# A change to a kernel

A Trainium2 kernel in Tile for eight cores. Each change is traced through the code before it is run; then its result is given, and at the end why.

## The inputs

From the reference program:

~~~python
D_MODEL = 1024
BATCH = 1
SEQ = 256
DEPTH = 2
N_A_LAYERS = DEPTH // 2
N_B_LAYERS = DEPTH - N_A_LAYERS
HEAD_DIM = 64
N_HEADS = D_MODEL // HEAD_DIM
DECAY_LORA = 64
AAA_LORA = 64
GATE_LORA = 160
N_SHIFT_MIX = 6
GN_EPS = 64e-5
RMS_EPS = 1e-6
SB_BLOCK = 128
N_GROUPS = 4
EXPERTS_PER_GROUP = 4
N_EXPERTS = N_GROUPS * EXPERTS_PER_GROUP
TOP_K_INNER = 2
D_EXPERT = 256
kernel_name = "yoco_rwkv7_stickbreak_hmoe"
_drawn_inputs = setup_float32
def setup_float32(seed: int = 0) -> dict:
    key = jax.random.key(0)
    ks = iter(jax.random.split(key, 48))
    C, H, N = D_MODEL, N_HEADS, HEAD_DIM
    nA, nB = N_A_LAYERS, N_B_LAYERS
    G, E, NE, F = N_GROUPS, EXPERTS_PER_GROUP, N_EXPERTS, D_EXPERT
    def nrm(shape, scale):
        return jax.random.normal(next(ks), shape, jnp.float32) * scale
    def unif(shape, lo, hi):
        return jax.random.uniform(next(ks), shape, jnp.float32, lo, hi)
    return {
        "x": nrm((BATCH, SEQ, C), 1.0),
        "norm_mix": 1.0 + nrm((DEPTH, C), 0.02),
        "norm_ffn": 1.0 + nrm((DEPTH, C), 0.02),
        "norm_kv": 1.0 + nrm((C,), 0.02),
        "norm_final": 1.0 + nrm((C,), 0.02),
        "rw_mix": unif((nA, N_SHIFT_MIX, C), 0.0, 1.0),
        "rw_w_rkv": nrm((nA, 3, C, C), C ** -0.5),
        "rw_w0": unif((nA, C), -5.0, -1.0),
        "rw_w1": nrm((nA, C, DECAY_LORA), C ** -0.5),
        "rw_w2": nrm((nA, DECAY_LORA, C), 0.1 * DECAY_LORA ** -0.5),
        "rw_a0": nrm((nA, C), 0.1),
        "rw_a1": nrm((nA, C, AAA_LORA), C ** -0.5),
        "rw_a2": nrm((nA, AAA_LORA, C), 0.1 * AAA_LORA ** -0.5),
        "rw_g1": nrm((nA, C, GATE_LORA), C ** -0.5),
        "rw_g2": nrm((nA, GATE_LORA, C), GATE_LORA ** -0.5),
        "rw_k_k": 0.85 + nrm((nA, C), 0.05),
        "rw_k_a": 1.0 + nrm((nA, C), 0.05),
        "rw_r_k": nrm((nA, H, N), 0.1),
        "rw_lnx_w": 1.0 + nrm((nA, C), 0.02),
        "rw_lnx_b": nrm((nA, C), 0.02),
        "rw_w_out": nrm((nA, C, C), C ** -0.5),
        "w_kv": nrm((C, 2 * C), C ** -0.5),
        "sb_w_q": nrm((nB, C, C), C ** -0.5),
        "sb_w_out": nrm((nB, C, C), C ** -0.5),
        "moe_w_group": nrm((DEPTH, C, G), C ** -0.5),
        "moe_b_group": nrm((DEPTH, G), 0.01),
        "moe_w_inner": nrm((DEPTH, C, G, E), C ** -0.5),
        "moe_b_inner": nrm((DEPTH, G, E), 0.01),
        "moe_w_gate": nrm((DEPTH, NE, C, F), C ** -0.5),
        "moe_w_up": nrm((DEPTH, NE, C, F), C ** -0.5),
        "moe_w_down": nrm((DEPTH, NE, F, C), F ** -0.5),
    }
def setup_float32(seed=0):
    import zlib
    import numpy as np
    out = dict(_drawn_inputs(seed))
    spreads = {}
    factors = {'norm_kv': 3.517,
     'norm_final': 8.281,
     'rw_w1': 6.683,
     'rw_w2': 6.596,
     'rw_lnx_w': 2.965,
     'rw_lnx_b': 2.845,
     'moe_b_group': 3.046,
     'moe_b_inner': 7.629}
    for name, (base, spread) in spreads.items():
        noise = np.random.default_rng([zlib.crc32(name.encode()), seed]).standard_normal(out[name].shape)
        drawn = base * np.exp(spread * noise) if base else spread * noise
        out[name] = __import__('jax').numpy.asarray(drawn.astype(out[name].dtype))
    for name, factor in factors.items():
        out[name] = (out[name] * factor).astype(out[name].dtype)
    return out
def setup_inputs():
    return {k: jnp.asarray(v).astype(jnp.bfloat16) for k, v in setup_float32(0).items()}
~~~

## The kernel

This version passes the check below. Parts that the changes do not touch are left out, as marked.

~~~python
import math
import numpy as np
import ml_dtypes
import concourse.bass as bass
from concourse import mybir
BF = mybir.dt.bfloat16
F32 = mybir.dt.float32
U8 = mybir.dt.uint8
HF = mybir.dt.float16
AF = mybir.ActivationFunctionType
OP = mybir.AluOpType
AX = mybir.AxisListType
ET = mybir.EngineType
# ... lines 14 to 17 left out
TAB_L = "natural_log_exp_and_others"
# ... lines 19 to 38 left out
def kernel(tc, ins, outs):
    nc = tc.nc
    act, dve, pool, pe, sp = nc.scalar, nc.vector, nc.gpsimd, nc.tensor, nc.sync
# ... lines 42 to 48 stand in the diff
            return cur[0].tile(shape, dt, name=name)
        def PS(dt=F32):
            return psp.tile([128, 512 if dt == F32 else 1024], dt, name="bank", tag="bank")
        act.preload_act_table_set(TAB_L)
# ... lines 53 to 57 left out
        packs = {
            "ident": eye, "bdh": blk, "bd64": blk / 64, "ones1k": np.full((128, 128), 1.0 / 1024),
# ... lines 60 to 68 left out
        cb_np = np.concatenate([np.asarray(v, np.float32) for v in packs.values()], axis=1).astype(ml_dtypes.bfloat16)
        ch_np = np.concatenate([eye, eye - blk / 64], axis=1).astype(np.float16)
# ... lines 71 to 77 stand in the diff
        d_cu, d_cf = nc.inline_tensor(cu_np, "cpack_u"), nc.inline_tensor(cf_np, "cpack_f")
        x = ins["x"]
        xt = rw.tile([128, 2, 1024], BF, name="xt")
        for t in range(2):
            sp.dma_start(out=xt[:, t, :], in_=x[0, t * 128:(t + 1) * 128, :])
        mixv = T([128, 6, 8], "mixv")
        act.dma_start(out=mixv[:], in_=ins["rw_mix"][0].rearrange("m (p j) -> p m j", j=8))
        cf = T([128, 32], "cf", F32)
        act.dma_start(out=cf[:], in_=d_cf[:])
        gmix = T([128, 2, 8], "gmix")
        act.dma_start(out=gmix[:], in_=ins["norm_mix"].rearrange("l (p j) -> p l j", j=8))
        ch = T([128, 256], "ch", HF)
        sp.dma_start(out=ch[:], in_=d_ch[:])
        w1 = rw.tile([128, 8, 64], BF, name="w1")
        a1 = rw.tile([128, 8, 64], BF, name="a1")
        g1 = rw.tile([128, 8, 160], BF, name="g1")
        wrkv = rw.tile([128, 3, 8, 128], BF, name="wrkv")
        def load_rkv(n):
            sp.dma_start(out=wrkv[:, n], in_=ins["rw_w_rkv"][0, n].rearrange("(p j) n -> p j n", j=8))
        sp.dma_start(out=w1[:], in_=ins["rw_w1"][0].rearrange("(p j) n -> p j n", j=8))
        sp.dma_start(out=a1[:], in_=ins["rw_a1"][0].rearrange("(p j) n -> p j n", j=8))
# ... lines 99 to 101 left out
        sp.dma_start(out=wa2[0:64, :], in_=ins["rw_w2"][0])
        sp.dma_start(out=wa2[64:128, :], in_=ins["rw_a2"][0])
        cv = T([128, 8], "cv")
        for i, n in enumerate(["rw_w0", "rw_a0", "rw_k_k", "rw_k_a"]):
            pool.dma_start(out=cv[:, i:i + 1], in_=ins[n].rearrange("o c -> c o"))
        cbt = T([128, off], "cbt")
        sp.dma_start(out=cbt[:], in_=d_cb[:])
        load_rkv(2)
        cut = T([128, 5 * 128], "cut", U8)
        sp.dma_start(out=cut[:], in_=d_cu[:])
        sp.dma_start(out=g1[:], in_=ins["rw_g1"][0].rearrange("(p j) n -> p j n", j=8))
        g2a = T([128, 128], "g2a")
        g2b = T([32, 128], "g2b")
        sp.dma_start(out=g2a[:], in_=ins["rw_g2"][0, 0:128, :])
        sp.dma_start(out=g2b[:], in_=ins["rw_g2"][0, 128:160, :])
        for i, n in enumerate(["rw_lnx_w", "rw_lnx_b"]):
            sp.dma_start(out=cv[:, 4 + i:5 + i], in_=ins[n].rearrange("o c -> c o"))
        sp.dma_start(out=cv[:, 6:7], in_=ins["rw_r_k"].rearrange("o h (c u) -> (o h c) u", u=1))
        xo = T([32, 1024], "xo")
        sp.dma_start(out=xo[:], in_=x[0, bass.ds(pid * 32, 32), :])
        gffn = T([128, 2, 8], "gffn")
        sp.dma_start(out=gffn[:], in_=ins["norm_ffn"].rearrange("l (p j) -> p l j", j=8))
        wo = [T([128, 8, 1024], "wo0"), T([128, 8, 1024], "wo1")]
        sp.dma_start(out=wo[0][:], in_=ins["rw_w_out"][0].rearrange("(r p) c -> p r c", p=128))
        wg_ = T([128, 2, 32], "wg_")
        wi_ = T([128, 2, 32], "wi_")
        sp.dma_start(out=wg_[:], in_=ins["moe_w_group"].rearrange("l (p j) g -> p l (j g)", j=8))
        sp.dma_start(out=wi_[:], in_=ins["moe_w_inner"].rearrange("l (p j) o e -> p l (j o e)", j=8))
        brow = T([1, 2, 8], "brow")
        sp.dma_start(out=brow[:, :, 0:4], in_=ins["moe_b_group"].rearrange("(o l) g -> o l g", o=1))
        sp.dma_start(out=brow[:, :, 4:8], in_=ins["moe_b_inner"].rearrange("l o e -> o l e"))
# ... lines 133 to 136 left out
        wdn = T([128, 2, 4, 1024], "wdn")
# ... lines 138 to 140 left out
        def load_moe(l):
            for e in range(4):
                sp.dma_start(out=wgate[:, l, e], in_=ins["moe_w_gate"][l, e].rearrange("(p j) f -> p j f", j=8))
                sp.dma_start(out=wup[:, l, e], in_=ins["moe_w_up"][l, e].rearrange("(p j) f -> p j f", j=8))
            sp.dma_start(out=wdn[:, l], in_=ins["moe_w_down"][l].rearrange("e f c -> f e c"))
        load_moe(0)
        sp.dma_start(out=gkv[:], in_=ins["norm_kv"].rearrange("(p j) -> p j", j=8))
        sp.dma_start(out=gfin[:], in_=ins["norm_final"].rearrange("(p j) -> p j", j=8))
        sp.dma_start(out=wq[:], in_=ins["sb_w_q"][0].rearrange("(p j) n -> p j n", j=8))
# ... lines 150 to 157 stand in the diff
        ident, bdh, bd64, ones1k = C("ident"), C("bdh"), C("bd64"), C("ones1k")
        ntri, mbias = C("ntri"), C("mbias")
        identh, cmat = ch[:, 0:128], ch[:, 128:256]
        m3 = cut[:, 256:640].rearrange("p (a s) -> p a s", a=3)
        mab = cut[:, 0:256].rearrange("p (a s) -> p a s", a=2)
        eps_rms, eps_gn = cf[:, 0:1], cf[:, 1:2]
        id8 = cf[0:8, 20:28]
        warm = T([128, 512], "warm")
        dve.memset(warm[:], 1.0)
# ... lines 167 to 172 left out
        def v2(ap):
            return ap.rearrange("p (t s) -> p t s", t=2)
# ... lines 175 to 180 stand in the diff
        pool.memset(hsel[:], 0.0)
        pool.memset(hsel[0:64, 0:1], 1.0)
        pool.memset(hsel[64:128, 1:2], 1.0)
# ... lines 184 to 206 stand in the diff
                                     accum_out=md[:, t:t + 1])
# ... lines 208 to 248 stand in the diff
        dve.tensor_copy(cvf[:, 0:4], cv[:, 0:4])
        dve.tensor_scalar(cvf[:, 7:10], cvf[:, 0:3], 0.5, None, OP.mult)
        dve.tensor_scalar(cvf[:, 3:4], cvf[:, 3:4], 0.5, None, OP.mult)
        dve.tensor_scalar(cvf[:, 10:11], cvf[:, 3:4], -1.0, 1.0, OP.mult, OP.add)
        kk_, lw_, lb_, rk_ = cvf[:, 2:3], cvf[:, 4:5], cvf[:, 5:6], cvf[:, 6:7]
        def mm_hn(out, w):
            return [lambda j=j: pe.matmul(out, lhsT=w[:, j], rhs=hn[:, j, :], start=(j == 0), stop=False, skip_group_check=True) for j in range(8)]
        def mm_xx(out, w):
            return [lambda j=j: pe.matmul(out, lhsT=w[:, j], rhs=xx[:, j, :], start=False, stop=(j == 7), skip_group_check=True) for j in range(8)]
        def run(l, n=None):
            for _ in range(len(l) if n is None else min(n, len(l))):
                l.pop(0)()
        def flat(ap):
            return ap.rearrange("p j m c -> p j (m c)")
        pwa, pk, pr = PS(), PS(), PS()
        run(mm_hn(pwa[:, 0:256], flat(wa1[:])))
        run(mm_hn(pk[:, 0:256], wrkv[:, 1]))
        run(mm_xx(pwa[:, 0:256], flat(wa1q[:])))
        twa = T([128, 256], "twa")
        act.activation(twa[0:64, :], pwa[0:64, 0:256], AF.Tanh)
        dve.tensor_copy(twa[64:128, :], pwa[64:128, 0:256])
        mk_ = mm_xx(pk[:, 0:256], wrq[:, 1])
        run(mk_, 4)
        pza, pzb = PS(), PS()
        pe.matmul(pza[:, 0:256], lhsT=wa2[0:64, :], rhs=twa[0:64, :], start=True, stop=True)
        pe.matmul(pzb[:, 0:256], lhsT=wa2[64:128, :], rhs=twa[64:128, :], start=True, stop=True)
# ... lines 275 to 355 stand in the diff
            b = pMr[t][h] = PS()
            pe.matmul(b[:, 0:128], lhsT=BT[hs, t, :], rhs=AR[hs, t, 1, :], start=True, stop=True)
# ... lines 358 to 386 stand in the diff
                    for h in range(2):
                        pe.matmul(Wt_(t, h), lhsT=ident, rhs=ident, start=False, stop=True, skip_group_check=True)
# ... lines 389 to 486 stand in the diff
            with tc.collective(replica_groups=G8, shared_outs=[o for o, _ in parts], sems=len(parts)) as cc:
                incs = [cc.remote_dma_broadcast_einops(o, i, remote_sem=s, **kw) for s, (o, i) in zip(cc.sems, parts)]
                for s, inc, (o, _) in zip(cc.sems, incs, parts):
                    cc.wait_inc(s, inc, acquire=[o])
        oh8 = T([128, 8], "oh8", F32)
        dve.tensor_copy(oh8[:], cf[:, bass.ds(4 + 7 - pid, 8)])
# ... lines 493 to 495 left out
        pool.tensor_copy(wr[:, :, :, 4:8], wi_[:].rearrange("p l (j g) -> p l j g", g=4))
        def out_proj(src, w, hprev, name):
# ... lines 498 to 514 stand in the diff
            else:
                hg = h
# ... lines 517 to 522 stand in the diff
            z = T([128, 8, 32], "z" + name, dt)
            dve.tensor_tensor(z[:], hg[:], rstd[:].unsqueeze(1).to_broadcast([128, 8, 32]), OP.mult)
            return z
        def gather(z, name):
            za = [T([128, 8, 4, 32], "za%d%s" % (i, name), HF) for i in range(2)]
# ... lines 528 to 530 left out
        def moe(l, za, h, name):
            act.preload_act_table_set(TAB_E)
            lg = T([128, 2, 12], "lg" + name, F32)
            pool.memset(lg[:], -1e30)
            gu = [PS()]
            def gateup(e, js):
                for i, w in enumerate([wgate, wup]):
                    for j in js:
# ... lines 539 to 545 stand in the diff
                pe.matmul(plt[0:8, 0:256], lhsT=wr[:, l, j, :], rhs=za(j), start=False, stop=(j == 7))
            gateup(0, range(4, 8))
            lgt = T([8, 256], "lgt" + name, F32)
            act.copy(lgt[:], plt[0:8, 0:256])
            plg = PS()
            for t in range(2):
                pe.transpose(plg[:, t * 8:(t + 1) * 8], lgt[:, t * 128:(t + 1) * 128], id8)
            gu.append(PS())
            gateup(1, range(8))
            dve.tensor_copy(lg[:, :, 0:8], plg[:, 0:16].rearrange("p (t g) -> p t g", t=2))
            gmax = T([128, 2, 1], "gmax" + name, F32)
            dve.tensor_reduce(gmax[:], lg[:, :, 0:4], axis=AX.X, op=OP.max)
            m8 = T([128, 2, 8], "m8" + name, F32)
            for t in range(2):
                dve.max(m8[:, t, :], lg[:, t, 4:12])
            d = T([128, 2, 8], "d" + name, F32)
            dve.tensor_tensor(d[:, :, 0:4], lg[:, :, 0:4], gmax[:].to_broadcast([128, 2, 4]), OP.subtract)
            dve.tensor_tensor(d[:, :, 4:8], lg[:, :, 4:8], m8[:, :, 0:1].to_broadcast([128, 2, 4]), OP.subtract)
            ee = T([128, 2, 8], "ee" + name, F32)
            act.activation(ee[:], d[:], AF.Exp)
            mk = T([128, 2, 4], "mk" + name, F32)
            dve.tensor_tensor(mk[:], lg[:, :, 4:8], m8[:, :, 1:2].to_broadcast([128, 2, 4]), OP.is_ge)
            gl = T([128, 2, 4], "gl" + name, F32)
            dve.tensor_tensor(gl[:], d[:, :, 0:4], ohg.unsqueeze(1).to_broadcast([128, 2, 4]), OP.mult)
            go = T([128, 2, 1], "go" + name, F32)
            dve.tensor_reduce(go[:], gl[:], axis=AX.X, op=OP.add)
# ... lines 572 to 575 left out
            dve.tensor_reduce(s2[:], ee[:].rearrange("p t (a g) -> p t a g", a=2), axis=AX.X, op=OP.add)
# ... lines 577 to 581 left out
            dve.tensor_tensor(gate[:], ee[:, :, 4:8], den[:].to_broadcast([128, 2, 4]), OP.mult)
# ... lines 583 to 588 stand in the diff
                act.activation(th[e][:], b[:, 0:256], AF.Tanh, scale=0.5)
                s1[e] = mp.tile([128, 256], BF, name="s1", tag="s1", bufs=2)
                dve.scalar_tensor_tensor(s1[e][:], th[e][:], 1.0, b[:, 0:256], OP.add, OP.mult)
            def gated(e):
                ug = mp.tile([128, 256], BF, name="ug", tag="ug", bufs=2)
                dve.tensor_tensor(ug[:], gu[e][:, 256:512], gb[:, e, :], OP.mult)
# ... lines 595 to 600 stand in the diff
                    e = e2 * 2 + ee_
                    for t in range(2):
                        pe.matmul(pgb[:, ee_ * 256 + t * 128:ee_ * 256 + (t + 1) * 128],
                                  lhsT=gate[:, t, e:e + 1].to_broadcast([128, 128]), rhs=ident, start=True, stop=True)
# ... lines 605 to 647 stand in the diff
        za1 = gather(z1, "g0")
        h2 = moe(0, za1, h1, "m0")
        wqs = T([128, 8, 128], "wqs", HF)
        wks = T([128, 8, 128], "wks", HF)
        wvs = T([128, 8, 128], "wvs", HF)
        for o_, w_, g_ in ((wqs, wq, gmix[:, 1, :]), (wks, wk, gkv[:]), (wvs, wv, gkv[:])):
            pool.tensor_tensor(o_[:], w_[:], g_.unsqueeze(2).to_broadcast([128, 8, 128]), OP.mult)
        z2 = rms(h2, None, "r1")
# ... lines 656 to 662 stand in the diff
                    pe.matmul(b[:, 0:256], lhsT=w[:, j, :], rhs=za2(j), start=(j == 0), stop=(j == 7))
        act.activation(qk[:, 0, :], bq[:, 0:256], AF.Copy, scale=0.125)
        dve.tensor_copy(qk[:, 1, :], bk[:, 0:256])
        def scores(b, h, last):
            hs = slice(64 * h, 64 * h + 64)
            pe.matmul(b[:, 0:256], lhsT=qk[hs, 1, 0:128], rhs=qk[hs, 0, :], start=True, stop=False, skip_group_check=True)
            pe.matmul(b[:, 0:128], lhsT=ident, rhs=mbias, start=False, stop=last, skip_group_check=True)
            pe.matmul(b[:, 256:384], lhsT=qk[hs, 1, 128:256], rhs=qk[hs, 0, 128:256], start=False, stop=False, skip_group_check=True)
            pe.matmul(b[:, 256:384], lhsT=ident, rhs=mbias, start=False, stop=last, skip_group_check=True)
        b1 = [PS(), PS()]
# ... lines 673 to 676 left out
        b2 = [PS(), PS()]
# ... lines 678 to 682 left out
        u = T([128, 2, 384], "u", HF)
        at = T([128, 2, 384], "at", HF)
        for h in range(2):
            dve.tensor_scalar(ab[:, h], b1[h][:, 0:384], 40.0, None, OP.min)
        for h in range(2):
            act.activation(ex[:, h], ab[:, h], AF.Exp)
            act.activation(ln[:, h], ex[:, h], AF.Ln, bias=1.0)
        for h in range(2):
            dve.tensor_tensor(u[:, h], b1[h][:, 0:384], ln[:, h], OP.max)
        vt2 = T([128, 256], "vt2", HF)
# ... lines 693 to 706 left out
        for h in range(2):
            hs = slice(64 * h, 64 * h + 64)
# ... lines 709 to 727 left out
        sp.dma_start(out=outs[0][0].rearrange("(r p) c -> p r c", p=32), in_=fa[:])
        mp.release()
~~~

## The check

Each version is built for the chip and then run in the instruction-level simulator with its race detector on. The run must end, and the outputs must be finite and agree with the reference within bounds. A version can fail by a data race, a semaphore race, a deadlock, NaN or inf, wrong values, a read of memory that it has not written, or a refusal by the build. The simulator fills memory that was never written with NaN and refuses most reads of bytes that still belong to an earlier tile. Tile gives a tile its slot at its first write; tiles of one tag take their slots in the order in which the code first writes them, while other ready work may be reordered; a deadlock over slots is found when the kernel is built.

## Change 1, to the kernel above

~~~diff
--- before.py
+++ after.py
@@ -42,7 +42,7 @@
     pid = nc.partition_id()
     C0 = 0.5 * math.exp(-0.5)
     with tc.sbuf_pool(name="sb", bufs=1) as sb, tc.psum_pool(name="ps", bufs=8) as psp, \
-            tc.manual_schedule(engines={ET.Activation, ET.PE, ET.DVE}):
+            tc.manual_schedule(engines={ET.Activation, ET.PE, ET.DVE, ET.SP}):
         rw = tc.alloc_tile_pool(name="rw", bufs=1)
         cur = [sb]
         def T(shape, name, dt=BF):
@@ -71,7 +71,7 @@
         mlt_, mle_ = (P < Fq), (P <= Fq)
         cu_np = np.concatenate([mlt_, mlt_, mle_, mlt_, mle_], axis=1).astype(np.uint8)
         cf_np = np.zeros((128, 32), np.float32)
-        cf_np[:, 0:4] = [1e-6, 64e-5, 0.0, 0.0]
+        cf_np[:, 0:4] = [1e-6, 64e-5, C0, -C0]
         cf_np[:, 4 + 6:4 + 8] = 1.0
         cf_np[0:8, 20:28] = np.eye(8)
         d_cb, d_ch = nc.inline_tensor(cb_np, "cpack_b"), nc.inline_tensor(ch_np, "cpack_h")
@@ -150,8 +150,6 @@
         wkvr = ins["w_kv"].rearrange("(p j) n -> p j n", j=8)
         sp.dma_start(out=wk[:], in_=wkvr[:, :, bass.ds(pid * 128, 128)])
         sp.dma_start(out=wv[:], in_=wkvr[:, :, bass.ds(pid * 128 + 1024, 128)])
-        sp.dma_start(out=wo[1][:], in_=ins["sb_w_out"][0].rearrange("(r p) c -> p r c", p=128))
-        load_moe(1)
         def C(n):
             o, w = where[n]
             return cbt[:, o:o + w]
@@ -175,6 +173,8 @@
         cur[0] = rw
         cz = T([128, 2, 132], "cz", F32)
         pool.memset(cz[:], 0.0)
+        identf = T([128, 128], "identf", F32)
+        pool.tensor_copy(identf[:], identh)
         mhalf = T([128, 4], "mhalf", F32)
         pool.memset(mhalf[:], -0.5)
         hsel = T([128, 2], "hsel")
@@ -184,23 +184,31 @@
         S1 = T([128, 128], "S1")
         pool.memset(S1[:], 0.0)
         MMab = T([128, 2, 2, 128], "MMab")
-        pool.memset(MMab[:], 0.0)
+        dve.memset(MMab[:], 0.0)
         MMr = T([128, 2, 2, 3, 128], "MMr")
         pool.memset(MMr[:], 0.0)
         Zs = {}
         for m in LV:
             Zs[m] = T([128, 2, 2, 128], "Z%d" % m)
-            pool.memset(Zs[m][:], 0.0)
+            if m in (1, 2):
+                dve.memset(Zs[m][:], 0.0)
+            elif m in (4, 8):
+                act.activation(Zs[m][:].rearrange("p t h s -> p (t h s)"), warm[:], AF.Copy, scale=0.0)
+            else:
+                pool.memset(Zs[m][:], 0.0)
         def dummy(bank, n, k=512):
             for _ in range(n):
                 pe.matmul(bank[:, 0:k], lhsT=warm[:, 0:128], rhs=warm[:, 0:k], start=True, stop=True)
-        bt = [PS() for _ in range(4)]
-        dummy(bt[0], 11)
+        bt = [PS(HF) for _ in range(2)]
+        wb = PS()
+        dummy(wb, 11)
         ms = T([128, 2], "ms", F32)
         md = T([128, 2], "md", F32)
         scr = T([128, 2, 1024], "scr")
         rs = T([128, 2], "rs", F32)
         diag = T([128, 2, 128], "diag", HF)
+        gmf = T([128, 2, 8], "gmf", F32)
+        mixf = T([128, 6, 8], "mixf", F32)
         for t in range(2):
             act.activation(scr[:, t, 0:512], xt[:, t, 0:512], AF.Square, scale=1.0 / 32, accum_out=ms[:, t:t + 1])
             dve.scalar_tensor_tensor(scr[:, t, 512:1024], xt[:, t, 512:1024], 1.0 / 1024, xt[:, t, 512:1024], OP.mult, OP.mult,
@@ -208,41 +216,39 @@
             dve.scalar_tensor_tensor(md[:, t:t + 1], ms[:, t:t + 1], 1e-6, md[:, t:t + 1], OP.add, OP.add)
             act.activation(rs[:, t:t + 1], md[:, t:t + 1], AF.Ln)
             act.activation(rs[:, t:t + 1], rs[:, t:t + 1], AF.Exp, scale=-0.5)
-            if t == 0:
-                mixf = T([128, 6, 8], "mixf", F32)
-                gmf = T([128, 2, 8], "gmf", F32)
+            if t == 1:
+                dve.tensor_copy(gmf[:], gmix[:])
             dve.tensor_scalar(diag[:, t, :], identh, rs[:, t:t + 1], None, OP.mult)
-        dve.tensor_copy(gmf[:], gmix[:])
         act.preload_act_table_set(TAB_E)
         wa1 = T([128, 8, 2, 64], "wa1")
         dve.tensor_copy(wa1[:, :, 0, :], w1[:])
         dve.tensor_copy(wa1[:, :, 1, :], a1[:])
-        dve.tensor_copy(mixf[:], mixv[:])
         hn = T([128, 8, 256], "hn", HF)
         xx = T([128, 8, 256], "xx", HF)
         for t in range(2):
             for j in range(8):
-                pe.matmul(bt[j // 2][:, (j % 2) * 256 + t * 128:(j % 2) * 256 + (t + 1) * 128],
+                pe.matmul(bt[j // 4][:, (j % 4) * 256 + t * 128:(j % 4) * 256 + (t + 1) * 128],
                           lhsT=xt[:, t, :].rearrange("p (q j) -> p j q", j=8)[:, j, :], rhs=diag[:, t, :], start=True, stop=True)
         for j in range(8):
-            src = bt[j // 2][:, (j % 2) * 256:(j % 2) * 256 + 256]
+            src = bt[j // 4][:, (j % 4) * 256:(j % 4) * 256 + 256]
             if j in (1, 3, 6):
                 act.activation(hn[:, j, :], src, AF.Copy, scale=gmf[:, 0, j:j + 1])
             else:
                 dve.tensor_scalar(hn[:, j, :], src, gmf[:, 0, j:j + 1], None, OP.mult)
+            if j == 4:
+                dve.tensor_copy(mixf[:], mixv[:])
         wa1q = T([128, 8, 2, 64], "wa1q", HF)
         g1q = T([128, 8, 160], "g1q", HF)
         wrq = T([128, 3, 8, 128], "wrq", HF)
         def bmix(n, w):
             return mixv[:, n, :].unsqueeze(2).to_broadcast([128, 8, w])
+        pool.tensor_tensor(wa1q[:], wa1[:], mixv[:, 3:5, :].rearrange("p m j -> p j m").unsqueeze(3).to_broadcast([128, 8, 2, 64]), OP.mult)
         pool.tensor_tensor(wrq[:, 1], wrkv[:, 1], bmix(1, 128), OP.mult)
         pool.tensor_tensor(wrq[:, 2], wrkv[:, 2], bmix(2, 128), OP.mult)
         pool.tensor_tensor(g1q[:], g1[:], bmix(5, 160), OP.mult)
-        dve.tensor_tensor(wa1q[:], wa1[:], mixv[:, 3:5, :].rearrange("p m j -> p j m").unsqueeze(3).to_broadcast([128, 8, 2, 64]), OP.mult)
-        for j in range(8):
-            dve.tensor_tensor(xx[:, j, 1:256], hn[:, j, 0:255], hn[:, j, 1:256], OP.subtract)
-            if j == 0:
-                dve.tensor_scalar(xx[:, :, 0], hn[:, :, 0], -1.0, None, OP.mult)
+        dve.tensor_scalar(xx[:, :, 0], hn[:, :, 0], -1.0, None, OP.mult)
+        for a, b in ((0, 2), (2, 4), (4, 6), (6, 8)):
+            dve.tensor_tensor(xx[:, a:b, 1:256], hn[:, a:b, 0:255], hn[:, a:b, 1:256], OP.subtract)
         for j in range(8):
             act.activation(wrq[:, 0, j, :], wrkv[:, 0, j, :], AF.Copy, scale=mixf[:, 0, j:j + 1])
         cvf = T([128, 12], "cvf", F32)
@@ -275,81 +281,65 @@
         run(mk_)
         thw = T([128, 256], "thw", F32)
         act.activation(thw[:], pza[:, 0:256], AF.Tanh, bias=cvf[:, 7:8], scale=0.5)
+        ksq = T([128, 256], "ksq")
+        act.activation(ksq[:], pk[:, 0:256], AF.Square, scale=kk_)
         tha = T([128, 256], "tha", F32)
         act.activation(tha[:], pzb[:, 0:256], AF.Tanh, bias=cvf[:, 8:9], scale=0.5)
-        ksq = T([128, 256], "ksq")
-        act.activation(ksq[:], pk[:, 0:256], AF.Square, scale=kk_)
+        act.preload_act_table_set(TAB_L)
+        run(mm_hn(pr[:, 0:256], wrkv[:, 0]))
         pn = pv = pvm = PS()
         for t in range(2):
             pe.matmul(pn[:, t * 2:t * 2 + 2], lhsT=ksq[:, t * 128:(t + 1) * 128], rhs=hsel[:], start=True, stop=True)
-        run(mm_hn(pr[:, 0:256], wrkv[:, 0]))
+        run(mm_xx(pr[:, 0:256], wrq[:, 0]))
         rn = T([128, 4], "rn", F32)
         E1 = T([128, 2, 132], "E1", F32)
         E2 = T([128, 2, 132], "E2", F32)
         cbias = T([128, 2, 2], "cbias", F32)
+        kh = T([128, 256], "kh", F32)
         for t in range(2):
             dve.tensor_tensor_scan(cz[:, t, 1:129], onesb[:], thw[:, t * 128:(t + 1) * 128], 0.0, OP.add, OP.add)
-            if t == 0:
-                dve.tensor_scalar(rn[:], pn[:, 0:4], 1e-24, None, OP.max)
-                pool.tensor_tensor(rn[:], rn[:], mhalf[:], OP.pow)
-            dve.tensor_scalar(cbias[:, t, 0:1], cz[:, t, 64:65], C0, None, OP.mult)
-            dve.tensor_scalar(cbias[:, t, 1:2], cz[:, t, 64:65], -C0, None, OP.mult)
+            dve.tensor_tensor(cbias[:, t, :], cz[:, t, 64:65].to_broadcast([128, 2]), cf[:, 2:4], OP.mult)
             act.activation(E1[:, t, 0:129], cz[:, t, 0:129], AF.Exp, scale=-C0, bias=cbias[:, t, 0:1])
             act.activation(E2[:, t, 0:129], cz[:, t, 0:129], AF.Exp, scale=C0, bias=cbias[:, t, 1:2])
-        identf = T([128, 128], "identf", F32)
-        pool.tensor_copy(identf[:], identh)
-        for t in range(2):
-            for h in range(2):
-                pe.matmul(pn[64 * h:64 * h + 64, 256 + t * 128:256 + (t + 1) * 128],
-                          lhsT=rn[:, t * 2 + h:t * 2 + h + 1].to_broadcast([128, 64]), rhs=identf[:], start=True, stop=True)
-        run(mm_xx(pr[:, 0:256], wrq[:, 0]))
+        dve.tensor_scalar(rn[:], pn[:, 0:4], 1e-24, None, OP.max)
+        pool.tensor_tensor(rn[:], rn[:], mhalf[:], OP.pow)
+        dve.tensor_scalar(kh[:], pk[:, 0:256], cvf[:, 9:10], None, OP.mult)
         km = T([128, 256], "km", F32)
         dve.tensor_scalar(km[:], tha[:], cvf[:, 3:4], cvf[:, 10:11], OP.mult, OP.add)
         k2 = T([128, 256], "k2", F32)
         dve.tensor_tensor(k2[:], pk[:, 0:256], km[:], OP.mult)
-        kh = T([128, 256], "kh", F32)
-        dve.tensor_scalar(kh[:], pk[:, 0:256], cvf[:, 9:10], None, OP.mult)
-        dve.tensor_tensor(kh[:], kh[:], pn[:, 256:512], OP.mult)
+        for t in range(2):
+            for h in range(2):
+                pe.matmul(pn[64 * h:64 * h + 64, 256 + t * 128:256 + (t + 1) * 128],
+                          lhsT=rn[:, t * 2 + h:t * 2 + h + 1].to_broadcast([128, 64]), rhs=identf[:], start=True, stop=True)
         bb = T([128, 256], "bb", F32)
-        dve.scalar_tensor_tensor(bb[:], tha[:], 1.0, kh[:], OP.add, OP.mult)
         AR = T([128, 2, 2, 128], "AR")
         BT = T([128, 2, 128], "BT")
         KT = T([128, 2, 128], "KT")
+        dve.tensor_tensor(kh[:], kh[:], pn[:, 256:512], OP.mult)
+        dve.scalar_tensor_tensor(bb[:], tha[:], 1.0, kh[:], OP.add, OP.mult)
         run(mm_hn(pv[:, 0:256], wrkv[:, 2]))
-        pab = [PS(), PS()]
         mv_ = mm_xx(pv[:, 0:256], wrq[:, 2])
+        pab = [[PS(), PS()], [PS(), PS()]]
         for t in range(2):
             c = slice(t * 128, (t + 1) * 128)
             dve.scalar_tensor_tensor(AR[:, t, 0, :], kh[:, c], -2.0, E1[:, t, 0:128], OP.mult, OP.mult)
             dve.tensor_tensor(BT[:, t, :], bb[:, c], E2[:, t, 1:129], OP.mult)
             for h in range(2):
                 hs = slice(64 * h, 64 * h + 64)
-                pe.matmul(pab[h][:, c], lhsT=BT[hs, t, :], rhs=AR[hs, t, 0, :], start=True, stop=True)
-            run(mv_, 4)
+                pe.matmul(pab[t][h][:, 0:128], lhsT=BT[hs, t, :], rhs=AR[hs, t, 0, :], start=True, stop=True)
+        run(mv_)
         for t in range(2):
             for h in range(2):
-                dve.copy_predicated(MMab[:, t, h], mab[:, 0], pab[h][:, t * 128:(t + 1) * 128])
+                dve.copy_predicated(MMab[:, t, h], mab[:, 0], pab[t][h][:, 0:128])
+        for t in range(2):
+            c = slice(t * 128, (t + 1) * 128)
+            dve.tensor_tensor(AR[:, t, 1, :], pr[:, c], E1[:, t, 1:129], OP.mult)
+            if t == 0:
+                dve.tensor_tensor(KT[:, t, :], k2[:, c], E2[:, t, 1:129], OP.mult)
         vT = T([128, 256], "vT", HF)
         act.copy(vT[:], pv[:, 0:256])
-        pW, pWt = PS(), PS()
-        def W_(t, h):
-            return pW[:, t * 256 + h * 128:t * 256 + (h + 1) * 128]
-        def Wt_(t, h):
-            return pWt[:, t * 256 + h * 128:t * 256 + (h + 1) * 128]
-        def ev(ap, m):
-            return ap.rearrange("p h (q u c) -> p h q u c", u=2, c=m)[:, :, :, 0, :]
-        def ev1(ap, m):
-            return ap.rearrange("p (q u c) -> p q u c", u=2, c=m)[:, :, 0, :]
-        for t in range(2):
-            for h in range(2):
-                pe.matmul(W_(t, h), lhsT=MMab[:, t, h, :], rhs=ident, start=(t + h == 0), stop=False, skip_group_check=True)
-            for h in range(2):
-                pe.matmul(Wt_(t, h), lhsT=ident, rhs=MMab[:, t, h, :], start=(t + h == 0), stop=False, skip_group_check=True)
         pMr = [[None, None], [None, None]]
-        for t in range(2):
-            c = slice(t * 128, (t + 1) * 128)
-            dve.tensor_tensor(AR[:, t, 1, :], pr[:, c], E1[:, t, 1:129], OP.mult)
-            dve.tensor_tensor(KT[:, t, :], k2[:, c], E2[:, t, 1:129], OP.mult)
         rkk = T([128, 256], "rkk")
         def chunk_mats(t, h):
             hs = slice(64 * h, 64 * h + 64)
@@ -358,29 +348,81 @@
             pe.matmul(b[:, 128:384], lhsT=KT[hs, t, :], rhs=AR[hs, t].rearrange("p a s -> p (a s)"), start=True, stop=True)
         def chunk_evac(t, h):
             dve.copy_predicated(MMr[:, t, h], m3, pMr[t][h][:, 0:384].rearrange("p (a s) -> p a s", a=3))
+        bM0 = PS()
+        pW = [PS(), PS()]
+        def W_(t, h):
+            return pW[t][:, h * 128:(h + 1) * 128]
+        def Wt_(t, h):
+            return pW[t][:, 256 + h * 128:256 + (h + 1) * 128]
+        def ev(ap, m):
+            return ap.rearrange("p h (q u c) -> p h q u c", u=2, c=m)[:, :, :, 0, :]
+        def ev1(ap, m):
+            return ap.rearrange("p (q u c) -> p q u c", u=2, c=m)[:, :, 0, :]
+        for t in range(2):
+            for h in range(2):
+                pe.matmul(W_(t, h), lhsT=MMab[:, t, h, :], rhs=ident, start=(h == 0), stop=False, skip_group_check=True)
+            for h in range(2):
+                pe.matmul(Wt_(t, h), lhsT=ident, rhs=MMab[:, t, h, :], start=False, stop=False, skip_group_check=True)
         Vc = T([128, 2, 128], "Vc", HF)
         ABK = T([128, 3, 128], "ABK")
         AMV = T([128, 2, 2, 128], "AMV")
-        pg = [None]
+        pg, pmv, ptr = [None], [None], [None]
         lg = []
         sg1 = T([128, 256], "sg1", HF)
         sg2 = T([32, 256], "sg2", HF)
-        tg = T([128, 2, 256], "tg")
-        pt_ = [None]
-        h0 = T([128, 8, 32], "h0", F32) if False else sb.tile([128, 8, 32], F32, name="h0")
+        eg = T([128, 2, 256], "eg", F32)
+        h0 = sb.tile([128, 8, 32], F32, name="h0")
         WT = T([128, 2, 2, 128], "WT")
+        def gap(li, t):
+            if (li, t) == (0, 0):
+                for tt in range(2):
+                    pe.matmul(pvm[:, tt * 128:(tt + 1) * 128], lhsT=vT[:, tt * 128:(tt + 1) * 128], rhs=cmat, start=True, stop=True)
+                dve.tensor_copy(cvf[:, 4:7], cv[:, 4:7])
+                dve.scalar_tensor_tensor(rkk[:], pr[:, 0:256], rk_, k2[:], OP.mult, OP.mult)
+            if (li, t) == (0, 1):
+                act.copy(Vc[:], v2(pvm[:, 0:256]))
+                hs = slice(0, 64)
+                pMr[0][0] = bM0
+                pe.matmul(bM0[:, 0:128], lhsT=BT[hs, 0, :], rhs=AR[hs, 0, 1, :], start=True, stop=True)
+                pe.matmul(bM0[:, 128:384], lhsT=KT[hs, 0, :], rhs=AR[hs, 0].rearrange("p a s -> p (a s)"), start=True, stop=True)
+                dve.tensor_tensor(KT[:, 1, :], k2[:, 128:256], E2[:, 1, 1:129], OP.mult)
+            if (li, t) == (1, 0):
+                chunk_mats(0, 1)
+            if (li, t) == (1, 1):
+                chunk_evac(0, 0)
+                chunk_mats(1, 0)
+            if (li, t) == (2, 0):
+                chunk_mats(1, 1)
+            if (li, t) == (2, 1):
+                chunk_evac(0, 1)
+                ptr[0] = PS(BF)
+                pe.transpose(ptr[0][:, 0:128], AR[:, 1, 0, :], ident)
+                pe.transpose(ptr[0][:, 128:256], BT[:, 0, :], ident)
+                pe.transpose(ptr[0][:, 256:384], KT[:, 0, :], ident)
+                pg[0] = PS()
+                lg.extend(mm_hn(pg[0][:, 0:256], g1[:, :, 0:128]) + mm_xx(pg[0][:, 0:256], g1q[:, :, 0:128]))
+                lg.extend(mm_hn(pg[0][0:32, 256:512], g1[:, :, 128:160]) + mm_xx(pg[0][0:32, 256:512], g1q[:, :, 128:160]))
+            if (li, t) == (3, 0):
+                act.copy(ABK[:], ptr[0][:, 0:384].rearrange("p (a s) -> p a s", a=3))
+                pool.tensor_copy(AMV[:, 1, :, 0:64], ABK[:, 0, :].rearrange("p (h j) -> p h j", h=2))
+            if (li, t) == (3, 1):
+                chunk_evac(1, 0)
+            if (li, t) == (4, 1):
+                chunk_evac(1, 1)
+            if (li, t) == (5, 0):
+                pmv[0] = PS()
+                for q in range(4):
+                    pe.matmul(pmv[0][:, q * 64:(q + 1) * 64], lhsT=MMr[:, q // 2, q % 2, 1, :], rhs=Vc[:, q // 2, (q % 2) * 64:(q % 2) * 64 + 64], start=True, stop=True)
+            if (li, t) == (5, 1):
+                dve.tensor_copy(AMV[:, :, :, 64:128], pmv[0][:, 0:256].rearrange("p (t h i) -> p t h i", t=2, h=2))
+            run(lg, 4)
         for li, m in enumerate(LV):
             nb = 64 // m
             Z = Zs[m]
             wt = MMab if m == 1 else WT
             for t in range(2):
-                wv_ = ev(pW[:, t * 256:(t + 1) * 256].rearrange("p (h s) -> p h s", h=2), m)
+                wv_ = ev(pW[t][:, 0:256].rearrange("p (h s) -> p h s", h=2), m)
                 dve.tensor_tensor(ev(Z[:, t], m), wv_, C("lvm%d" % m).rearrange("p (q c) -> p q c", c=m).unsqueeze(1).to_broadcast([128, 2, nb, m]), OP.mult)
-                if t == 0 and li == 0:
-                    dve.tensor_copy(cvf[:, 4:7], cv[:, 4:7])
-                    dve.scalar_tensor_tensor(rkk[:], pr[:, 0:256], rk_, k2[:], OP.mult, OP.mult)
-                if t == 1 and 1 <= li <= 4:
-                    chunk_evac(*divmod(li - 1, 2))
                 for h in range(2):
                     pe.matmul(Wt_(t, h), lhsT=Z[:, t, h, :], rhs=wt[:, t, h, :], start=False, stop=False, skip_group_check=True)
                 if m == 64:
@@ -389,98 +431,84 @@
                 else:
                     for h in range(2):
                         pe.matmul(ev1(W_(t, h), m), lhsT=wt[:, t, h, :], rhs=ev(Z[:, t], m)[:, h], start=False, stop=False, skip_group_check=True)
-                act.copy(WT[:, t], pWt[:, t * 256:(t + 1) * 256].rearrange("p (h s) -> p h s", h=2))
-                if t == 0 and li < 4:
-                    chunk_mats(*divmod(li, 2))
-                if t == 1:
-                    if li == 0:
-                        for tt in range(2):
-                            pe.matmul(pvm[:, tt * 128:(tt + 1) * 128], lhsT=vT[:, tt * 128:(tt + 1) * 128], rhs=cmat, start=True, stop=True)
-                        act.copy(Vc[:], v2(pvm[:, 0:256]))
-                    if li == 1:
-                        pt_[0] = PS(BF)
-                        pe.transpose(pt_[0][:, 0:128], AR[:, 1, 0, :], ident)
-                        pe.transpose(pt_[0][:, 128:256], BT[:, 0, :], ident)
-                        pe.transpose(pt_[0][:, 256:384], KT[:, 0, :], ident)
-                        act.copy(ABK[:], pt_[0][:, 0:384].rearrange("p (a s) -> p a s", a=3))
-                        pool.tensor_copy(AMV[:, 1, :, 0:64], ABK[:, 0, :].rearrange("p (h j) -> p h j", h=2))
-                        pg[0] = PS()
-                        lg += mm_hn(pg[0][:, 0:256], g1[:, :, 0:128]) + mm_xx(pg[0][:, 0:256], g1q[:, :, 0:128])
-                        lg += mm_hn(pg[0][0:32, 256:512], g1[:, :, 128:160]) + mm_xx(pg[0][0:32, 256:512], g1q[:, :, 128:160])
-                    if li == 6:
-                        run(lg)
-                if li >= 1 and lg:
-                    run(lg, 3)
-        act.activation(tg[:, 0, :], pg[0][:, 0:256], AF.Tanh, scale=0.5)
-        act.activation(tg[0:32, 1, :], pg[0][0:32, 256:512], AF.Tanh, scale=0.5)
-        act.preload_act_table_set(TAB_L)
-        dve.tensor_scalar(sg1[:], tg[:, 0, :], 0.5, 0.5, OP.mult, OP.add)
-        dve.tensor_scalar(sg2[:], tg[0:32, 1, :], 0.5, 0.5, OP.mult, OP.add)
-        pmv = PS()
-        for t in range(2):
-            for h in range(2):
-                q = 2 * t + h
-                pe.matmul(pmv[:, q * 64:(q + 1) * 64], lhsT=MMr[:, t, h, 1, :], rhs=Vc[:, t, h * 64:(h + 1) * 64], start=True, stop=True)
-        dve.tensor_copy(AMV[:, :, :, 64:128], pmv[:, 0:256].rearrange("p (t h i) -> p t h i", t=2, h=2))
-        px = PS()
+                act.copy(WT[:, t], pW[t][:, 256:512].rearrange("p (h s) -> p h s", h=2))
+                if m < 64:
+                    gap(li, t)
+        run(lg)
+        for i, np_ in ((0, 128), (1, 32)):
+            o = eg[0:np_, i, :]
+            act.activation(o, pg[0][0:np_, i * 256:(i + 1) * 256], AF.Exp, scale=-1.0)
+            act.activation(o, o, AF.Ln, bias=1.0)
+            act.activation((sg1, sg2)[i][:], o, AF.Exp, scale=-1.0)
+        px, px1 = PS(), PS()
         XU = T([128, 2, 2, 128], "XU")
         for h in range(2):
             pe.matmul(px[:, h * 64:(h + 1) * 64], lhsT=WT[:, 0, h, :], rhs=AMV[:, 0, h, 64:128], start=True, stop=True)
         for h in range(2):
-            pe.matmul(px[:, 128 + h * 128:128 + (h + 1) * 128], lhsT=WT[:, 1, h, :], rhs=AMV[:, 1, h, :], start=True, stop=True)
+            pe.matmul(px1[:, h * 128:(h + 1) * 128], lhsT=WT[:, 1, h, :], rhs=AMV[:, 1, h, :], start=True, stop=True)
         dve.tensor_copy(XU[:, 0, :, 64:128], px[:, 0:128].rearrange("p (h i) -> p h i", h=2))
-        act.copy(XU[:, 1], px[:, 128:384].rearrange("p (h i) -> p h i", h=2))
-        pgs = PS()
-        pe.matmul(pgs[:, 0:256], lhsT=g2a[:], rhs=sg1[:], start=True, stop=False)
-        pe.matmul(pgs[:, 0:256], lhsT=g2b[:], rhs=sg2[:], start=False, stop=True)
+        dve.tensor_copy(XU[:, 1], px1[:, 0:256].rearrange("p (h i) -> p h i", h=2))
         ps1 = PS()
         for h in range(2):
             hs = slice(64 * h, 64 * h + 64)
             pe.matmul(ps1[hs, 0:64], lhsT=ABK[:, 2, hs], rhs=Vc[:, 0, hs], start=True, stop=False)
             pe.matmul(ps1[hs, 0:64], lhsT=ABK[:, 1, hs], rhs=XU[:, 0, h, 64:128], start=False, stop=True)
+        pyr = PS()
+        for h in range(2):
+            hs = slice(64 * h, 64 * h + 64)
+            pe.matmul(pyr[hs, 0:128], lhsT=XU[:, 1, h, 0:64], rhs=MMr[:, 1, h, 0, :], start=True, stop=True)
         sc = T([128, 1], "sc", F32)
         dve.tensor_tensor(sc[:], E1[:, 0, 128:129], E2[:, 1, 0:1], OP.mult)
         for h in range(2):
             hs = slice(64 * h, 64 * h + 64)
             dve.tensor_scalar(S1[hs, hs], ps1[hs, 0:64], sc[hs, :], None, OP.mult)
-        pyr = PS()
-        for h in range(2):
-            hs = slice(64 * h, 64 * h + 64)
-            pe.matmul(pyr[hs, 0:128], lhsT=XU[:, 1, h, 0:64], rhs=MMr[:, 1, h, 0, :], start=True, stop=True)
         YR = T([128, 128], "YR")
         dve.tensor_tensor(YR[:], pyr[:, 0:128], AR[:, 1, 1, :], OP.add)
-        py = PS()
+        py = [PS(), PS()]
         for t in range(2):
             for h in range(2):
                 hs = slice(64 * h, 64 * h + 64)
-                o = py[hs, t * 128:(t + 1) * 128]
+                o = py[t][hs, 0:128]
                 pe.matmul(o, lhsT=Vc[:, t, hs], rhs=MMr[:, t, h, 2, :], start=True, stop=False, skip_group_check=True)
                 pe.matmul(o, lhsT=XU[:, t, h, 64:128], rhs=MMr[:, t, h, 0, :], start=False, stop=(t == 0), skip_group_check=True)
-        pe.matmul(pgs[:, 256:512], lhsT=bdh, rhs=rkk[:], start=True, stop=True)
-        pe.matmul(py[:, 128:256], lhsT=S1[:], rhs=YR[:], start=False, stop=True, skip_group_check=True)
+        pe.matmul(py[1][:, 0:128], lhsT=S1[:], rhs=YR[:], start=False, stop=True, skip_group_check=True)
+        pgs, psb = PS(), PS()
+        pe.matmul(pgs[:, 0:256], lhsT=g2a[:], rhs=sg1[:], start=True, stop=False)
+        pe.matmul(pgs[:, 0:256], lhsT=g2b[:], rhs=sg2[:], start=False, stop=True)
+        pe.matmul(psb[:, 0:256], lhsT=bdh, rhs=rkk[:], start=True, stop=True)
+        ysq = T([128, 2, 128], "ysq")
+        rg = T([128, 2, 128], "rg", F32)
+        pvr = PS()
         G1 = T([128, 256], "G1", F32)
-        act.activation(G1[:], pgs[:, 0:256], AF.Copy, scale=lw_)
         q1 = T([128, 256], "q1", F32)
-        dve.tensor_tensor(q1[:], pgs[:, 256:512], vT[:], OP.mult)
         G2 = T([128, 256], "G2", F32)
+        y1 = T([128, 2, 128], "y1", F32)
+        y2 = T([128, 2, 128], "y2", F32)
+        yg = sb.tile([128, 8, 32], HF, name="yg")
+        def gn_stat(t):
+            act.activation(ysq[:, t], py[t][:, 0:128], AF.Square)
+            pe.matmul(pvr[:, t * 128:(t + 1) * 128], lhsT=bd64, rhs=ysq[:, t], start=True, stop=True)
+        def gn_rstd(t):
+            act.activation(rg[:, t], pvr[:, t * 128:(t + 1) * 128], AF.Ln, bias=eps_gn)
+            act.activation(rg[:, t], rg[:, t], AF.Exp, scale=-0.5)
+        gn_stat(0)
+        gn_stat(1)
+        dve.tensor_scalar(G1[:], pgs[:, 0:256], lw_, None, OP.mult)
+        for t in range(2):
+            dve.tensor_tensor(y1[:, t], py[t][:, 0:128], G1[:, t * 128:(t + 1) * 128], OP.mult)
+        dve.tensor_tensor(q1[:], psb[:, 0:256], vT[:], OP.mult)
         dve.scalar_tensor_tensor(G2[:], q1[:], lb_, pgs[:, 0:256], OP.add, OP.mult)
-        ysq = T([128, 256], "ysq")
-        act.activation(ysq[:], py[:, 0:256], AF.Square)
-        y1 = T([128, 256], "y1", F32)
-        dve.tensor_tensor(y1[:], py[:, 0:256], G1[:], OP.mult)
-        pvr = PS()
-        pe.matmul(pvr[:, 0:256], lhsT=bd64, rhs=ysq[:], start=True, stop=True)
-        rg = T([128, 256], "rg", F32)
-        act.activation(rg[:], pvr[:, 0:256], AF.Ln, bias=eps_gn)
-        act.activation(rg[:], rg[:], AF.Exp, scale=-0.5)
-        y2 = T([128, 256], "y2", F32)
-        dve.tensor_tensor(y2[:], y1[:], rg[:], OP.mult)
-        yg = sb.tile([128, 8, 32], HF, name="yg")
-        dve.tensor_tensor(yg[:], y2[:].rearrange("p (s f) -> p s f", s=8), G2[:].rearrange("p (s f) -> p s f", s=8), OP.add)
+        gn_rstd(0)
+        gn_rstd(1)
+        for t in range(2):
+            dve.tensor_tensor(y2[:, t], y1[:, t], rg[:, t], OP.mult)
+            dve.tensor_tensor(yg[:, 4 * t:4 * t + 4], y2[:, t].rearrange("p (s f) -> p s f", s=4),
+                              G2[:, t * 128:(t + 1) * 128].rearrange("p (s f) -> p s f", s=4), OP.add)
         pxo = PS(BF)
         for j in range(8):
             pe.transpose(pxo[:, j * 32:(j + 1) * 32], xo[:].rearrange("p (q j) -> p j q", j=8)[:, j, :], ident[0:32, 0:32])
         act.copy(h0[:], pxo[:, 0:256].rearrange("p (j t) -> p j t", j=8))
+        dummy(pyr, 4)
         rw.release()
         cur[0] = mp = tc.alloc_tile_pool(name="mp", bufs=1, reuse_waits="tile")
         def exchange(parts, **kw):
@@ -498,17 +526,18 @@
             rcv = T([128, 8, 32], "rcv" + name, HF)
             exchange([(rcv[:], src[:])], rearrange="R p S f -> S p R f")
             po = PS()
-            dummy(po, 3)
             for j in range(8):
                 for r in range(8):
                     pe.matmul(po[:, j * 32:(j + 1) * 32], lhsT=w[:, r, :].rearrange("p (q j) -> p j q", j=8)[:, j, :],
                               rhs=rcv[:, r, :], start=(r == 0), stop=(r == 7))
+            dummy(PS(), 1)
             h = T([128, 8, 32], "h" + name, F32)
             dve.tensor_tensor(h[:], hprev[:], po[:, 0:256].rearrange("p (j t) -> p j t", j=8), OP.add)
             return h
         def rms(h, gains, name, dt=HF):
             sq = T([128, 8, 32], "sq" + name)
-            act.activation(sq[:], h[:], AF.Square)
+            for i in range(2):
+                act.activation(sq[:, 4 * i:4 * i + 4], h[:, 4 * i:4 * i + 4], AF.Square)
             if gains is not None:
                 hg = T([128, 8, 32], "hg" + name, F32)
                 dve.tensor_tensor(hg[:], h[:], gains.unsqueeze(2).to_broadcast([128, 8, 32]), OP.mult)
@@ -517,6 +546,7 @@
             pm = PS()
             for j in range(8):
                 pe.matmul(pm[:, 0:32], lhsT=ones1k, rhs=sq[:, j, :], start=(j == 0), stop=(j == 7))
+            dummy(PS(), 4)
             rstd = T([128, 32], "rstd" + name, F32)
             act.activation(rstd[:], pm[:, 0:32], AF.Ln, bias=eps_rms)
             act.activation(rstd[:], rstd[:], AF.Exp, scale=-0.5)
@@ -539,7 +569,6 @@
                         pe.matmul(gu[e][:, i * 256:(i + 1) * 256], lhsT=w[:, l, e, j, :], rhs=za(j),
                                   start=(i + j == 0), stop=(j == 7), skip_group_check=True)
             plt = PS()
-            dummy(plt, 4)
             gateup(0, range(4))
             pe.matmul(plt[0:8, 0:256], lhsT=brow[:, l, :], rhs=ones1[:], start=True, stop=False)
             for j in range(8):
@@ -583,6 +612,10 @@
             gb = T([128, 4, 256], "gb" + name)
             hh = T([128, 4, 256], "hh" + name)
             th, s1 = [None] * 4, [None] * 4
+            if l == 0:
+                dve.tensor_copy(wo[1][0:1, 0, 0:1], lg[0:1, 0, 0:1])
+                sp.dma_start(out=wo[1][:], in_=ins["sb_w_out"][0].rearrange("(r p) c -> p r c", p=128))
+                load_moe(1)
             def silu(e):
                 b = gu[e]
                 th[e] = mp.tile([128, 256], BF, name="th", tag="th", bufs=2)
@@ -595,6 +628,8 @@
                 dve.tensor_tensor(hh[:, e, :], s1[e][:], ug[:], OP.mult)
             silu(0)
             silu(1)
+            gu.append(PS())
+            gateup(2, range(8))
             for e2 in range(2):
                 pgb = PS()
                 for ee_ in range(2):
@@ -605,43 +640,42 @@
                 act.copy(gb[:, 2 * e2:2 * e2 + 2, :], pgb[:].rearrange("p (a s) -> p a s", a=2))
             gated(0)
             gated(1)
+            gu.append(PS())
+            gateup(3, range(8))
             for e in (2, 3):
-                gu.append(PS())
-                gateup(e, range(8))
                 silu(e)
                 gated(e)
             act.preload_act_table_set(TAB_L)
             pout = [T([128, 8, 4, 32], "pout%d%s" % (i, name)) for i in range(2)]
-            pd = [PS() for _ in range(2)]
-            def down(b, j, es):
+            pd = [PS() for _ in range(4)]
+            def down(j, es):
                 for e in es:
-                    pe.matmul(b[:, (j % 2) * 256:(j % 2 + 1) * 256],
-                              lhsT=wdn[:, l, e, :].rearrange("p (q j) -> p j q", j=8)[:, j, :],
-                              rhs=hh[:, e, :], start=(e == 0 and j % 2 == 0), stop=(e == 3), skip_group_check=True)
-            def evac(b, j):
-                src = b[:, (j % 2) * 256:(j % 2 + 1) * 256].rearrange("p (s t) -> p s t", s=8)
+                    pe.matmul(pd[j][:, 0:256], lhsT=wdn[:, l, e, :].rearrange("p (q j) -> p j q", j=8)[:, j, :],
+                              rhs=hh[:, e, :], start=(e == 0), stop=(e == 3), skip_group_check=True)
+            def evac(j):
+                src = pd[j][:, 0:256].rearrange("p (s t) -> p s t", s=8)
                 if j % 2 == 0:
                     dve.tensor_copy(pout[j // 4][:, :, j % 4, :], src)
                 else:
                     act.copy(pout[j // 4][:, :, j % 4, :], src)
             for j in range(4):
-                down(pd[j // 2], j, (0, 1, 2))
+                down(j, (0, 1, 2))
             for j in range(4):
-                down(pd[j // 2], j, (3,))
-                evac(pd[j // 2], j)
-            pd += [PS() for _ in range(2)]
+                down(j, (3,))
+                evac(j)
+            pd += [PS() for _ in range(4)]
             for j in range(4, 8):
-                down(pd[j // 2], j, (0, 1, 2, 3))
-                evac(pd[j // 2], j)
+                down(j, (0, 1, 2, 3))
+                evac(j)
             rc = [T([128, 8, 128], "rc%d%s" % (i, name)) for i in range(2)]
             exchange([(rc[i][:], pout[i][:].rearrange("p s j t -> p s (j t)")) for i in range(2)], rearrange="R p S f -> S p R f")
             hn_ = T([128, 8, 32], "hm" + name, F32)
-            pr_ = PS()
-            dummy(pr_, 4)
+            dummy(PS(), 4)
             for i in range(2):
+                pr_ = PS()
                 for r in range(8):
-                    pe.matmul(pr_[:, i * 128:(i + 1) * 128], lhsT=ident, rhs=rc[i][:, r, :], start=(r == 0), stop=(r == 7))
-                dve.tensor_tensor(hn_[:, 4 * i:4 * i + 4], h[:, 4 * i:4 * i + 4], pr_[:, i * 128:(i + 1) * 128].rearrange("p (j t) -> p j t", j=4), OP.add)
+                    pe.matmul(pr_[:, 0:128], lhsT=ident, rhs=rc[i][:, r, :], start=(r == 0), stop=(r == 7))
+                dve.tensor_tensor(hn_[:, 4 * i:4 * i + 4], h[:, 4 * i:4 * i + 4], pr_[:, 0:128].rearrange("p (j t) -> p j t", j=4), OP.add)
             return hn_
         h1 = out_proj(yg, wo[0], h0, "a0")
         z1 = rms(h1, gffn[:, 0, :], "r0")
@@ -656,7 +690,6 @@
         za2 = gather(z2, "g1")
         qk = T([128, 2, 256], "qk", HF)
         bq, bk, pvt = PS(), PS(), PS()
-        dummy(bq, 4)
         for js in (range(4), range(4, 8)):
             for b, w in ((bq, wqs), (bk, wks)):
                 for j in js:
~~~

### Trace

1. Hunks in order.
- `manual_schedule` gains `ET.SP`. `cf_np[:, 0:4]` now ends in `C0, -C0`. The loads of `wo[1]` and `load_moe(1)` leave the start.
- `identf` moves up. Memsets of `MMab` and `Zs` are spread over DVE, ACT and Pool.
- `bt` becomes two `PS(HF)` banks, and the dummies go to a new bank `wb`.
- `gmf`, `mixf`, `wa1q` and `xx` are re-ordered.
- `ksq`, `rn`, `kh`, `cbias`, `KT` are re-ordered. `pab` becomes four banks, and `pW` is split by t instead of by W/Wt.
- Interleaved work moves into `gap(li, t)`. The gate's sigmoid becomes Exp/Ln/Exp in `eg`.
- `px`, `py`, `pgs`, `psb` get own banks, and group norm runs per t. `dummy(pyr, 4)` is added.
- `rms` squares in halves, and dummies get their own `PS()`.
- `moe`: `wo[1]` and layer 1 loads are issued behind a DVE copy, `gateup(2)` and `gateup(3)` come earlier, `pd` has one bank per j, and `pr_` one bank per i.

2. SP in program order. The start loads have no producer except free tiles. The new late group is `dve.tensor_copy(wo[1][0:1, 0, 0:1], lg[0:1, 0, 0:1])`, then the `wo[1]` DMA, which overwrites that element and so waits for the copy. Does the copy depend on anything behind that DMA? It needs `lg`, filled from `plg` in `moe(0)`, whose router weights `wg_` and `wi_` are loaded earlier on SP, as are the expert weights of `load_moe(0)`. `wgate[:, 1]` is first read in `moe(1)` and `wo[1]` in the second `out_proj`, both later. No cycle. The one element takes an fp32 to bf16 cast and is then overwritten.

3. `cf[:, 2:4]`. `cbias[:, t, :] = cz64 * [C0, -C0]` replaces two multiplications by the same constants, and `C0` is set before `cf_np`. The printed readers of `cf` use columns 0, 1, 4 onward and 20:28. Left-out lines could read column 2, but none printed does.

4. Zero fills. `act.activation(Zs[m]..., warm[:], AF.Copy, scale=0.0)`: `Zs[m]` is 2*2*128 = 512 columns, as is `warm`, which DVE set to 1.0 earlier. The result is finite zero. The Trainium skill's ScalarE activation page says copy is in every table set. All levels are filled before `ev(Z[:, t], m)` is written; Tile orders the two.

5. `bt` with HF. Index check: j = 0, t = 0 writes 0:128 of `bt[0]`; j = 3, t = 1 writes 896:1024, that is bytes 1792:2048, the bank's end; j = 4 goes to `bt[1]` at 0; j = 7 ends at 1024 of `bt[1]`. Each matmul has `start=True, stop=True`, so no fp16 partial sum is added to and bit clearing by the next start harms nothing. Is the operand legal? The Trainium skill's PSUM page gives TensorE output as fp32 on trn2, except transposes, which write the input dtype. These calls are `pe.matmul`, not `pe.transpose`, though a diagonal `rhs` makes them a scaled transpose. The page's measured wrong data for narrow writes are of VectorE and ScalarE; it gives no silicon measurement of a plain fp16 matmul output on trn2. Whether the builder enforces the rule on TensorE is not in the printed lines, so this stays an open risk of H. If accepted, values are x times rstd, a few units, and fp16 rounding is harmless since `hn` is fp16 anyway.

6. Front end values. `gmf` is copied at t = 1, before any `hn`. `mixf` is copied by DVE at j = 4, before ACT reads it for `wrq[:, 0]`. `wa1q` on Pool needs `wa1` from DVE and `mixv` from DMA. The `xx` pairs (0,2)...(6,8) cover all eight j for columns 1:256, and column 0 is set for all j beforehand. All match the former writes.

7. The shared bank `pn = pv = pvm`. `pn[:, 0:4]` is read by `rn`; columns 256:512 are written with four starts on separate half-partitions or separate columns, then read by `kh`. Only then does `run(mm_hn(pv[:, 0:256], ...))` start. `vT` reads it before `gap(0,0)` writes `pvm`, and `Vc` reads that in `gap(0,1)`. Program order agrees with each hazard. `identf` is written by Pool before the matmul reading it.

8. `pW[t]` holds W at 0:256 and Wt at 256:512. Could a start erase the other half? Only `W_(t, 0)` has start (h == 0) and it is the first matmul in the bank. It clears all bits; the three others have `start=False`, find clear bits and overwrite; later ones add. DVE reads W and ACT reads Wt in the same bank while PE writes it: Tile serializes same-bank pairs within one tensor. This closes it.

9. `gap` by hand, li 0 to 5. (0,0): `pvm`, `rkk`. (0,1): `Vc`, `bM0` from `KT[:, 0]`, then `KT[:, 1]`. (1,0): mats (0,1). (1,1): evac (0,0), mats (1,0), which reads `KT[:, 1]` already written. (2,0): mats (1,1). (2,1): evac (0,1), transposes, `pg` list of 32. (3,0): `ABK`. (3,1), (4,1): the remaining evacs. (5,0): `pmv` reads all four `MMr`. (5,1): `AMV`. From (2,1) to (5,1) there are seven gaps of 4 = 28 matmuls, and `run(lg)` issues the last 4. The second `pg` start falls after the first group's 16 are finished, so its bit clear loses no addition. `lg.extend` mutates the outer list without rebinding.

10. Bank liveness there. First writes in order: wb, bt0, bt1, pwa, pk, pza, pzb, pr, pn, four pab, pW0, pW1, bM0, and so on. At the four pab at most pk, pr, pn are also held: 7 of 8. With pr and pn held, the first `pW` write needs pab space; pab's reads by `copy_predicated` precede it and feed the same matmuls. Later at most two pW, three pMr, ptr, pg or pmv are held together. No slot waits on a later PE instruction.

11. Tail banks: px, px1, ps1, pyr, py0, py1, pgs, psb, pvr, pxo. `pyr` is held through `dummy(pyr, 4)`. The ninth and tenth can take px and px1, read by the `XU` copies that come before. `dummy(pyr, 4)` follows `YR`'s read. No cycle.

12. Numerics of the tail. exp(-ln(1+exp(-x))) is the sigmoid, formerly 0.5+0.5 tanh(x/2). `eg` rows 0:32 match `sg2`. TAB_L holds Exp and Ln. `py[1]` stays open (`stop=(t == 0)`) until S1 by YR, with no start on the same partitions between. `y1`, `q1`, `G2` each take one PSUM tensor. `G1`, `q1`, `G2` have their producers earlier.

13. `moe` banks: gu0, plt, plg, gu1, gu2, pgb, pgb, gu3, pd0..pd7. By pd0 to pd3, gu0, plt, plg, gu1 can be gone: `gated(0)` and `gated(1)` precede. pd4 to pd7 follow gu2, gu3, both pgb, all read by then, since `hh[:, 3]` feeds `down(j, (3,))`. The tags `th`, `s1`, `ug` with two buffers: `silu(2)` takes the slot of e = 0 after `gated(0)`. The `pd[j]` group starts at e = 0 and stops at e = 3, alone in its bank. `pr_` likewise. Dummy tiles hold finite `warm` products and are never read.

14. Weighing. Order, bank counts, accumulation bits and values close on the printed lines. The riskiest new access is the fp16 matmul output of step 5, where the PSUM page's rule stands against it but no printed line shows a refusal; each write there is one complete group, and the last in a bank ends exactly at the bank's 2048 bytes. The next risk, the moved `wo[1]` load, is closed by step 2: the DVE copy preceding it needs nothing that is behind that DMA. The forecast is a pass, with a build refusal over `bt` as the main alternative.

Verdict before the run: it passes the check (chance of passing: 62 in 100).

### Result

The version was refused by the build.

~~~text
AssertionError: matmul output must be fp32 out.dtype=float16
~~~

## Trying a fix

Step 5 found this as its open risk: the message's `out.dtype=float16` is the dtype of the `bt` banks from `PS(HF)`, the only printed `pe.matmul` outputs in fp16. This repair supplies fp32 banks, hence four of them, and the `j // 2` indexing that fits them.

~~~diff
--- before.py
+++ after.py
@@ -200,5 +200,5 @@
             for _ in range(n):
                 pe.matmul(bank[:, 0:k], lhsT=warm[:, 0:128], rhs=warm[:, 0:k], start=True, stop=True)
-        bt = [PS(HF) for _ in range(2)]
+        bt = [PS() for _ in range(4)]
         wb = PS()
         dummy(wb, 11)
@@ -228,8 +228,8 @@
         for t in range(2):
             for j in range(8):
-                pe.matmul(bt[j // 4][:, (j % 4) * 256 + t * 128:(j % 4) * 256 + (t + 1) * 128],
+                pe.matmul(bt[j // 2][:, (j % 2) * 256 + t * 128:(j % 2) * 256 + (t + 1) * 128],
                           lhsT=xt[:, t, :].rearrange("p (q j) -> p j q", j=8)[:, j, :], rhs=diag[:, t, :], start=True, stop=True)
         for j in range(8):
-            src = bt[j // 4][:, (j % 4) * 256:(j % 4) * 256 + 256]
+            src = bt[j // 2][:, (j % 2) * 256:(j % 2) * 256 + 256]
             if j in (1, 3, 6):
                 act.activation(hn[:, j, :], src, AF.Copy, scale=gmf[:, 0, j:j + 1])
~~~

Four fp32 banks hold two j of 256 columns each, 512 columns in all, so every front-end product is a legal output. `wb`, four `bt`, `pwa`, `pk` and `pza` fill eight banks, and `pzb` reuses `wb`, whose last dummy is earlier. The remaining risk is a fault that the refusal hid, in the late `wo[1]` load under the manual SP order or in the rearranged tail. A pass is more likely than not. Chance of passing: 77 in 100.

The patched version passed the check.

The run confirms that the fp32 `bt` banks remove the refusal, and that the rest of change 1, kept as it was, passes the check. The hunks were not tested one by one, and the patched version was not run on a chip. The patch cures the fault: all front-end products now go to fp32 outputs. It gives up one part of the change, the packing of four j into each of two banks.

## Why change 1 failed

The deciding rule is the Trainium skill's, on its PSUM page: on trn2 TensorE writes fp32, except in a transpose, which writes its input dtype uncast. The builder enforces it on the dtype of the output access pattern. Before the change these lines were safe because `PS()` defaults to F32. The other printed banks that are not fp32, `ptr[0]` and `pxo`, come from `PS(BF)` and are written by `pe.transpose`.

On a chip. The build refuses this version, so no program exists and nothing reaches a chip.

The trace in hindsight. Step 5 reached the deciding line and the deciding rule, then left them open: it noted that "these calls are `pe.matmul`, not `pe.transpose`, though a diagonal `rhs` makes them a scaled transpose", and treated the refusal as an unknown of the builder. Step 14 then forecast a pass. What was assumed is that a rule without a printed enforcement might not bind. A refusal by the build is a failure in this check, and the code pointed the same way, since `PS(BF)` banks are filled by `pe.transpose` alone. A diagonal `rhs` changes the values, not the kind of instruction.

Step 10's "7 of 8" is right as a bound: `pk`, `pr`, `pn` and the four `pab`. Its next sentence is off. `pk` has its last read, by `k2`, before the `pab` matmuls, so `pr`, `pn` and the four `pab` leave two of the eight banks for `pW`, which needs no `pab` space. The refusal does not turn on this. In the patched version four `bt` banks stand in place of the two in step 10's list, and it built and passed.

To carry over. When a change gives a PSUM tile a 2-byte dtype, check every TensorE instruction that writes it: on trn2 a matmul's output must be fp32, and only a transpose may write its 2-byte input dtype, even if the matmul's operand is diagonal.
